# A change to a kernel

A Trainium2 kernel in Tile. Each change is traced through the code before it is run; then its result is given, and at the end why.

## The inputs

From the reference program:

~~~python
D_MODEL = 1024
BATCH = 1
SEQ = 512
DEPTH = 1
PLE_DIM = 256
EPS = 1e-6
GLA_HEADS = 4
GLA_DK = D_MODEL // 2 // GLA_HEADS
GLA_DV = D_MODEL // GLA_HEADS
GLA_RANK = 16
GLA_TAU = 16.0
GLA_CHUNK = 64
GLA_QK_W = GLA_HEADS * GLA_DK
GLA_V_W = GLA_HEADS * GLA_DV
ATT_GROUPS = ((128, 1), (512, 4), (2048, 16))
ATT_HEADS_PER_GROUP = 4
ATT_HEAD_DIM = 128
N_ATT_GROUPS = len(ATT_GROUPS)
N_ATT_HEADS = N_ATT_GROUPS * ATT_HEADS_PER_GROUP
ATT_W = ATT_HEADS_PER_GROUP * ATT_HEAD_DIM
ATT_BLOCK = 128
REL_BUCKETS = 32
REL_MAX_DIST = 2048
D_FF = 4 * D_MODEL
NEG_INF = -1e30
SPLIT_SIZES = (GLA_QK_W, GLA_QK_W, GLA_V_W, GLA_V_W, GLA_RANK,
               N_ATT_GROUPS * 3 * ATT_W, 2 * D_MODEL)
IN_COLS = sum(SPLIT_SIZES)
kernel_name = "hybrid_gla_dilated_attn_gated_block"
_drawn_inputs = setup_inputs
def setup_inputs(seed: int = 0) -> dict:
    key = jax.random.key(seed)
    ks = jax.random.split(key, 20)
    def nrm(k, shape, scale):
        return jax.random.normal(k, shape, jnp.float32) * scale
    return {
        "x": nrm(ks[0], (BATCH, SEQ, D_MODEL), 1.0),
        "p": nrm(ks[1], (DEPTH, BATCH, SEQ, PLE_DIM), 1.0),
        "ln1": 1.0 + nrm(ks[2], (DEPTH, D_MODEL), 0.02),
        "w_in": nrm(ks[3], (DEPTH, D_MODEL, IN_COLS), D_MODEL ** -0.5),
        "w_a2": nrm(ks[4], (DEPTH, GLA_RANK, GLA_QK_W), GLA_RANK ** -0.5),
        "b_a": nrm(ks[5], (DEPTH, GLA_QK_W), 0.1),
        "gla_gn": 1.0 + nrm(ks[6], (DEPTH, GLA_V_W), 0.02),
        "w_o_gla": nrm(ks[7], (DEPTH, GLA_V_W, D_MODEL), GLA_V_W ** -0.5),
        "w_o_attn": nrm(ks[8], (DEPTH, ATT_W, D_MODEL), ATT_W ** -0.5),
        "w_out": nrm(ks[9], (DEPTH, D_MODEL, D_MODEL), D_MODEL ** -0.5),
        "ln2": 1.0 + nrm(ks[10], (DEPTH, D_MODEL), 0.02),
        "w_mlp1": nrm(ks[11], (DEPTH, D_MODEL, D_FF), D_MODEL ** -0.5),
        "w_mlp2": nrm(ks[12], (DEPTH, D_FF, D_MODEL), D_FF ** -0.5),
        "ln3": 1.0 + nrm(ks[13], (DEPTH, D_MODEL), 0.02),
        "w_pp": nrm(ks[14], (DEPTH, PLE_DIM, D_MODEL), PLE_DIM ** -0.5),
        "w_pg": nrm(ks[15], (DEPTH, D_MODEL, D_MODEL), D_MODEL ** -0.5),
        "rel_bias": nrm(ks[16], (REL_BUCKETS, N_ATT_HEADS), 0.5),
        "ln_f": 1.0 + nrm(ks[17], (D_MODEL,), 0.02),
    }
def setup_inputs(seed=0):
    import zlib
    import numpy as np
    out = dict(_drawn_inputs(seed))
    spreads = {}
    factors = {'ln1': 4.029,
     'b_a': 3.896,
     'gla_gn': 8.0,
     'ln2': 12.282,
     'ln3': 200.0,
     'ln_f': 23.689,
     'rel_bias': 2.988,
     'p': 8.0,
     'w_pp': 8.0,
     'w_pg': 8.0}
    for name, (base, spread) in spreads.items():
        noise = np.random.default_rng([zlib.crc32(name.encode()), seed]).standard_normal(out[name].shape)
        drawn = base * np.exp(spread * noise) if base else spread * noise
        out[name] = __import__('jax').numpy.asarray(drawn.astype(out[name].dtype))
    for name, factor in factors.items():
        out[name] = (out[name] * factor).astype(out[name].dtype)
    return out
~~~

## The kernel

This version passes the check below. Parts that the changes do not touch are left out, as marked.

~~~python
import math
from contextlib import ExitStack
import numpy as np
import concourse.bass as bass
import concourse.tile as tile
from concourse import mybir
from concourse._compat import with_exitstack
F32 = mybir.dt.float32
F32R = mybir.dt.float32r
I32 = mybir.dt.int32
AF = mybir.ActivationFunctionType
OP = mybir.AluOpType
AX = mybir.AxisListType
PSUM = bass.MemoryType.PSUM
DRAM = bass.MemoryType.DRAM
P = 128
T = 512
D = 1024
KC = D // P
EPS = 1e-6
NEG = -1e30
HD_SCALE = 128 ** -0.5
NS = 3
GQ, GK, GV, GR, GHA, ATT, GATE = 0, 512, 1024, 2048, 3072, 3088, 7696
def att_col(g, which):
    return ATT + (g * 3 + which) * 512
QUADS = ("quad", "quadt")
def weight_units():
    u = []
    def fm(name, src, col, n, row=0):
        for j in range(n):
            u.append((f"{name}.{j}", "fm", src, row, col + j * P))
    def tm(name, src, col):
        for i in range(4):
            u.append((f"{name}.{i}", "tm", src, i * 2 * P, col))
    fm("q0", "w_in", att_col(0, 0), 4)
    u = u[NS:]
    def quad(name, src, col, kind="quad"):
        for m, k in ((0, 0), (1, 0), (1, 1), (0, 1)):
            u.append((f"{name}.A{m + 1}{k + 1}", kind, src, k, col + m * (P if kind == "quad" else 256)))
# ... lines 41 to 72 left out
UNITS = weight_units()
UNIT = {u[0]: i for i, u in enumerate(UNITS)}
STAGES = (("A11", "B11", "a"), ("S1", "T1", "c"), ("A22", "T4", "d"), ("S2", "T2", "a"), ("A12", "B21", "b"),
          ("S4", "B22", "c"), ("S3", "T3", "a"))
BEGIN = {0: (((0, 0), "a"),), 1: (((1, 1), "c"),), 2: (((1, 0), "d"),), 3: (((0, 1), "a"),)}
END = {4: (((0, 0), "b"),), 5: (((0, 1), "c"),), 6: (((1, 1), "a"), ((1, 0), "a"))}
LEAD = 5
def operand_order():
    names = []
    for name, kind, *_ in UNITS:
        if kind not in QUADS:
            names.append(name)
        elif name.endswith("A11"):
            names += [f"{name[:-3]}{a}" for a, _, _ in STAGES]
    return names
OPERANDS = operand_order()
OPERAND = {n: i for i, n in enumerate(OPERANDS)}
EARLY = {max(i - LEAD, 0): n[:-4] for n, i in OPERAND.items() if n.endswith(".A11")}
C_LN2, C_LN3, C_BA, C_GN, C_LN1, C_LO, C_N = 0, 8, 16, 20, 28, 36, 38
W0, W12 = 384, 256
NU, NW, PIECE, WAYS = 69, 5, 8, 2
NRAW = 6
NWARM = 8
@with_exitstack
def block_kernel(ctx, tc, xT, ws, pT, wts, wha, wa2, vec, lnf, rel, onehot, ident_d, mask_d, out):
    nc = tc.nc
    V, S, TE, SY, GP = nc.vector, nc.scalar, nc.tensor, nc.sync, nc.gpsimd
    const = ctx.enter_context(tc.tile_pool(name="const", bufs=1))
    st = ctx.enter_context(tc.tile_pool(name="st", bufs=2))
    wst = ctx.enter_context(tc.tile_pool(name="wst", bufs=NRAW))
    wsp = ctx.enter_context(tc.tile_pool(name="wsp", bufs=1))
    ar = ctx.enter_context(tc.tile_pool(name="ar", bufs=NU))
    mm = ctx.enter_context(tc.tile_pool(name="mm", bufs=4, space=PSUM))
    sm = ctx.enter_context(tc.tile_pool(name="sm", bufs=4, space=PSUM))
    dr = ctx.enter_context(tc.tile_pool(name="dr", bufs=1, space=DRAM))
    ctx.enter_context(tc.manual_schedule())
    def u32(name="u"):
        return ar.tile([P, T], F32, tag="u", name=name)
    def u32r(name="ur"):
        return ar.tile([P, T], F32R, tag="u", name=name)
    def mmt():
        return mm.tile([P, T], F32, tag="mm", name="mmt")
    def smt():
        return sm.tile([P, T], F32, tag="sm", name="smt")
    side, later = [], []
    pace, since = [2048], [0]
    def step(columns=None):
        if later:
            later.pop(0)()
        since[0] += columns or pace[0]
        if side and since[0] >= pace[0]:
            since[0] = (since[0] - pace[0]) % pace[0]
            g = side.pop(0)
            if next(g, "end") != "end":
                side.insert(min(WAYS - 1, len(side)), g)
    def drain():
        while side or later:
            step()
    ready, raw = {}, {}
    done = [-4]
    def load(name):
        w = wst.tile([P, 1024], F32, tag="w", name="w")
        SY.dma_start(w, wts[UNIT[name]])
        return w
    def prepare(i):
        name = OPERANDS[i]
        if i in EARLY:
            q = EARLY[i]
            w = raw[f"{q}.S1"] = load(f"{q}.A21")
            GP.dma_start(w, wts[UNIT[f"{q}.A22"]], accum_op=OP.add)
        if name in UNIT:
            raw[name] = load(name)
    def sums(i):
        q, _, what = OPERANDS[i].rpartition(".")
        if what == "S2":
            w = raw[f"{q}.S2"] = raw[f"{q}.S1"]
            V.tensor_tensor(w, w, raw[f"{q}.A11"], op=OP.add)
            w = raw[f"{q}.S3"] = raw[f"{q}.A11"]
            GP.dma_start(w, wts[UNIT[f"{q}.A21"]], accum_op=OP.add)
        elif what == "S4":
            w = raw[f"{q}.S4"] = raw[f"{q}.S2"]
            V.tensor_tensor(w, w, raw[f"{q}.A12"], op=OP.add)
    def fetch(upto):
        while done[0] < min(upto, len(OPERANDS) - 1):
            i = done[0] = done[0] + 1
            if i >= 0:
                w, hi = ready[OPERANDS[i]]
                lo = wsp.tile([P, 1024], F32R, tag="lo", name="lo", bufs=NW - 1)
                V.tensor_tensor(lo, w, hi.bitcast(F32), op=OP.subtract)
                ready[OPERANDS[i]] = (hi, lo)
            if 0 <= i + 1 < len(OPERANDS):
                w = raw[OPERANDS[i + 1]]
                hi = wsp.tile([P, 1024], F32R, tag="hi", name="hi", bufs=NW)
# ... lines 166 to 171 left out
    def weight(name, ahead=NW - 3):
        fetch(OPERAND[name] + ahead)
        return ready[name]
    def run(mms, n=PIECE, shared=False):
        for i in range(0, len(mms), n):
            for o, l, r, a, b in mms[i:i + n]:
                TE.matmul(o, lhsT=l, rhs=r, start=a, stop=b, skip_group_check=shared)
            step(PIECE * r.shape[-1])
    def three(ps, pairs):
        res, n = [], len(pairs)
        for i, ((lh, ll), (rh, rl)) in enumerate(pairs):
            res += [(ps, lh, rh, i == 0, False), (ps, lh, rl, False, False), (ps, ll, rh, False, i == n - 1)]
        return res
    def cols(t, c):
        return t[0][:, c], t[1][:, c]
    def fm(name, rhs, off=0, w=None, ps=None):
        w = w or weight(name)
        ps = ps or mmt()
        run(three(ps, [(cols(w, slice(off + i * P, off + (i + 1) * P)), rhs[i]) for i in range(len(rhs))]))
        return ps
# ... lines 192 to 207 left out
    HT = T // 2
    def halves(t):
        return slice(t * HT, (t + 1) * HT)
    def strassen(name, xo, finish, tm=False, scale=1.0, extra=None):
        bank, sums = {}, {}
        def stage(op, xname, b):
# ... lines 214 to 231 left out
        def begin(c, b):
            def go():
                sums[c] = u32()
                S.activation(sums[c], bank[b], AF.Copy, scale=-scale if c[0] else scale)
            later.insert(0, go)
        def end(c, b):
            later.append(lambda: finish(*c, sums[c], bank[b]))
        for i, s in enumerate(STAGES):
            stage(*s)
# ... lines 241 to 244 left out
            if extra:
                extra(i)
    def add(m, out, s, ps, scale=1.0):
        if scale == 1.0:
            V.tensor_tensor(out, s, ps, op=OP.subtract if m else OP.add)
        else:
            V.scalar_tensor_tensor(out=out, in0=ps, scalar=-scale if m else scale, in1=s, op0=OP.mult, op1=OP.add)
    def split_hi(x, col=None):
        hi = u32r()
        if col is None:
            S.activation(hi, x, AF.Copy)
        else:
            S.activation(hi, x, AF.Copy, scale=col)
        return hi
    def split_lo(x, hi, col=None):
        lo = u32r()
        if col is None:
            V.tensor_tensor(lo, x, hi.bitcast(F32), op=OP.subtract)
        else:
            V.scalar_tensor_tensor(out=lo, in0=x, scalar=col, in1=hi.bitcast(F32), op0=OP.mult, op1=OP.subtract)
        return hi, lo
    def split(x, col=None):
        return split_lo(x, split_hi(x, col), col)
    def split_later(x, res, j):
        def first():
            hi = split_hi(x)
            later.append(lambda: res.__setitem__(j, split_lo(x, hi)))
        later.append(first)
    def rsqrt(r, ms, n):
        v = st.tile([P, n], F32, tag=f"rv{n}", name="rv", bufs=4)
        V.tensor_scalar(v, ms, EPS, None, op0=OP.add)
        GP.tensor_tensor(r, v, mh[:, 0:n], op=OP.pow)
    def square(x):
        t = u32()
        S.activation(t, x, AF.Square, scale=1.0 / 32.0)
        return t
    def rms_tok(acc):
        ps = smt()
        for i in range(4):
            TE.matmul(ps[:, i:i + 1], lhsT=acc[:, i * P:(i + 1) * P], rhs=ones[:, 0:1], start=True, stop=True)
        r = const.tile([P, 4], F32, name="rtok", bufs=3)
        rsqrt(r, ps[:, 0:4], 4)
        return r
    def rms_gen(acc, res, wait=0, gap=0):
# ... lines 289 to 302 left out
        bc = const.tile([P, T], F32, tag="rstd", name="rstd", bufs=2)
# ... lines 304 to 306 left out
    mh = const.tile([P, 4], F32, name="mh")
    V.memset(mh, -0.5)
    warm = const.tile([P, 4], F32, name="warm")
# ... lines 310 to 318 left out
    ident = const.tile([P, P], F32, name="ident")
    SY.dma_start(ident, ident_d)
    cv = const.tile([P, C_N], F32, name="cv")
    SY.dma_start(cv, vec)
    whs = const.tile([P, KC, 32], F32, name="whs")
    SY.dma_start(whs, wha)
    ones = const.tile([P, P], F32, name="ones")
    GP.memset(ones, 1.0)
    ones_r = const.tile([P, P], F32R, name="ones_r")
    S.activation(ones_r, ones, AF.Copy)
    pw = smt()
    for _ in range(NWARM):
        TE.matmul(pw[:, 0:P], lhsT=ones, rhs=ones, start=True, stop=True)
    rst = u32()
    GP.memset(rst, 1.0)
    GP.memset(rst[:, ::64], 0.0)
    xsr = []
    acc, sq = None, None
    q0ps = [mmt() for _ in range(NS)]
    for k in range(KC):
# ... lines 339 to 342 left out
        xh = split_hi(x, ln)
        V.tensor_tensor(lo[:, c], wr[k][:, c], hi[:, c].bitcast(F32), op=OP.subtract)
        xsr.append(split_lo(x, xh, ln))
        if k == 1:
# ... lines 347 to 356 left out
    V.tensor_tensor(acc, acc, sq, op=OP.add)
# ... lines 358 to 361 left out
    mask = const.tile([P, P], I32, name="mask")
    WB = W0 + 2 * W12
    bias0, bias12 = [], []
    xn, xs, tx = [], [None] * KC, {}
    def renorm():
        for j in range(KC + 1):
            if j < KC:
                t = u32()
                V.scalar_tensor_tensor(out=t, in0=xr[j], scalar=cv[:, C_LN1 + j:C_LN1 + j + 1], in1=norm1[1],
                                       op0=OP.mult, op1=OP.mult)
                xn.append((t, split_hi(t)))
            if j:
                xs[j - 1] = split_lo(*xn[j - 1])
            yield
    def minus(o, a, b):
        V.scalar_tensor_tensor(out=o, in0=a, scalar=-1.0, in1=b, op0=OP.mult, op1=OP.subtract)
    def xsums():
        for g in range(2):
            t1, t2, t3, t4 = (u32() for _ in range(4))
            for p in range(2):
                x0, x1 = (xn[4 * g + 2 * p + k][0] for k in range(2))
                o = halves(p)
                V.tensor_tensor(t1[:, o], x0[:, halves(0)], x0[:, halves(1)], op=OP.subtract)
                minus(t2[:, o], t1[:, o], x1[:, halves(1)])
                yield
                V.tensor_tensor(t3[:, o], x1[:, halves(1)], x0[:, halves(1)], op=OP.subtract)
                minus(t4[:, o], t2[:, o], x1[:, halves(0)])
                yield
            names, ts, hi = ("T1", "T2", "T3", "T4"), (t1, t2, t3, t4), [split_hi(t1)]
            for i in range(4):
                if i < 3:
                    hi.append(split_hi(ts[i + 1]))
                tx[names[i], g] = split_lo(ts[i], hi[i])
                yield
    def xs_op(name, pr):
        if name in ("B11", "B21", "B22"):
            return cols(xs[2 * pr + int(name[1]) - 1], halves(int(name[2]) - 1))
        return cols(tx[name, pr // 2], halves(pr % 2))
    def setup():
        yield from rms_gen([acc], norm1)
        side.append(renorm())
        GP.dma_start(mask, mask_d)
        wa = u32()
# ... lines 405 to 419 left out
        V.tensor_tensor(ha, pha, norm1[1], op=OP.mult)
# ... lines 421 to 424 left out
        V.scalar_tensor_tensor(out=wb, in0=wah.bitcast(F32), scalar=cv[:, C_LO + 1:C_LO + 2], in1=wa,
                               op0=OP.mult, op1=OP.add)
        zin.extend([wb, split(ha)])
        yield
        c_dram = dr.tile([4, WB], F32, name="c_dram")
# ... lines 430 to 437 left out
        cb_dram = dr.tile([4, P, WB], F32, name="cb_dram")
# ... lines 439 to 443 left out
            def band(o, w):
                return bass.AP(tensor=base.tensor, offset=base.offset + o + 127, ap=[[WB - 1, P], [1, w]])
            bt = u32()
            bias0.append(bt[:, 0:256])
            bias12.append(bt[:, 256:512])
            GP.dma_start(bt[:, 0:256], band(0, 256))
            for g in (0, 1):
                GP.dma_start(bt[:, 256 + g * P:256 + (g + 1) * P], band(W0 + g * W12, P))
        yield
    def cm(ap):
        return ap.rearrange("p (m c) -> p c m", c=4)
    def c3(ap):
        return ap.rearrange("p (c m) -> p c m", c=4)
    def qk0_evac(ps, scale):
        o = u32()
        V.scalar_tensor_tensor(out=o, in0=ps, scalar=scale, in1=norm1[1], op0=OP.mult, op1=OP.mult)
        return o
    def qk_cls(name, scale):
        res = []
        for j in range(4):
            o, ps = u32(), fm(f"{name}.{j}", xs)
            S.activation(c3(o), cm(ps), AF.Copy, scale=scale)
            res.append(o)
        return res
    def heads(name, scale, cls=False):
        res = [u32() for _ in range(4)]
        def finish(m, t, s, ps):
            for n in range(2):
                o, a, b = res[2 * n + m], s[:, halves(n)], ps[:, halves(n)]
                if cls:
                    o, a, b = c3(o)[:, :, t * 64:(t + 1) * 64], cm(a), cm(b)
                else:
                    o = o[:, halves(t)]
                add(m, o, a, b, scale)
        strassen(name, xs_op, finish, scale=scale)
        return res
    def values(name, parts=False):
        res = {}
        def finish(m, t, s, ps):
            add(m, s, s, ps)
            res[m, t] = s
            if parts:
                split_later(s, res, (m, t))
        strassen(name, xs_op, finish, tm=True)
        return res
    def values_cls(name):
        v_dram = dr.tile([T, 512], F32, name="v_dram")
        res, left = [], [4]
        def finish(m, t, s, ps):
            add(m, s, s, ps)
            GP.dma_start(v_dram[t * HT:(t + 1) * HT, m * HT:(m + 1) * HT].rearrange("(n p) c -> p n c", n=2),
                         s.rearrange("p (n c) -> p n c", n=2))
            left[0] -= 1
            if not left[0]:
                for c in range(4):
                    v = u32()
                    GP.dma_start(v, v_dram.rearrange("(m c) f -> c m f", c=4)[c])
                    res.append(v)
        strassen(name, xs_op, finish, tm=True)
        return res
    def softmax(ps, n0, bias, nm, sums, col, prob):
        p3 = ps.rearrange("p (a k) -> p a k", a=2)
        q3 = prob.rearrange("p (a k) -> p a k", a=2)
        if n0:
            for a, s in ((0, n0), (1, 0)):
                V.tensor_tensor(q3[:, a, s:], p3[:, a, s:], bias[:, s:], op=OP.add)
                V.tensor_reduce(nm[:, col + a:col + a + 1], q3[:, a, s:], axis=AX.X, op=OP.max, negate=True)
        else:
            V.tensor_tensor(q3, p3, bias[:, None, :].to_broadcast([P, 2, 256]), op=OP.add)
            V.tensor_reduce(nm[:, col:col + 2], q3, axis=AX.X, op=OP.max, negate=True)
        def exps():
            for a, s in ((0, n0), (1, 0)):
                S.activation(q3[:, a, s:], q3[:, a, s:], AF.Exp, bias=nm[:, col + a:col + a + 1],
                             accum_out=sums[:, col + a:col + a + 1])
        later.append(exps)
    st12 = const.tile([P, 2, 16], F32, name="st12")
    st0 = const.tile([P, 2, 16], F32, name="st0")
    sn = const.tile([P, 2, 16], F32, name="sn")
    p12, p0 = [], []
    def scores12():
        for h in range(4):
            for cp in range(2):
                ps = smt()
                for a in range(2):
                    c = slice((2 * cp + a) * P, (2 * cp + a + 1) * P)
                    TE.matmul(ps[:, a * 256:a * 256 + P], lhsT=q1[h][:, c], rhs=k1[h][:, c], start=True, stop=True)
                    TE.matmul(ps[:, a * 256 + P:a * 256 + 256], lhsT=q2[h][:, c], rhs=k2[h][:, c],
                              start=True, stop=True)
                yield
                pr = u32()
                softmax(ps, 0, bias12[h], st12[:, 0, :], st12[:, 1, :], h * 4 + cp * 2, pr)
                p12.append(pr)
        done12 = []
        later.append(lambda: done12.append(1))
        while not done12:
            yield
        s_dram = dr.tile([8, T], F32, name="s_dram")
        GP.dma_start(s_dram.rearrange("r (m c) -> m r c", c=4), st12.rearrange("p s (h c) -> p (s h) c", c=4))
        s_row = u32()
        GP.dma_start(s_row[0:32, 0:P], s_dram.rearrange("r (b t) -> (r b) t", b=4))
        for _ in range(6):
            yield
        pst = smt()
        TE.transpose(pst[:, 0:32], s_row[0:32, 0:P], ident[0:32, 0:32])
        yield
        V.tensor_copy(sn.rearrange("p a b -> p (a b)"), pst[:, 0:32])
    def scores0():
        for h in range(4):
            for bp in range(2):
                ps = smt()
                for a in range(2):
                    b = 2 * bp + a
                    lo = 0 if b else P
                    TE.matmul(ps[:, a * 256 + lo:a * 256 + 256], lhsT=q0[h][:, b * P:(b + 1) * P],
                              rhs=k0[h][:, (b - 1) * P + lo:(b + 1) * P], start=True, stop=True)
                yield
                pr = u32()
                softmax(ps, P if bp == 0 else 0, bias0[h], st0[:, 0, :], st0[:, 1, :], h * 4 + bp * 2, pr)
                p0.append(pr)
    cn0 = const.tile([P, 16], F32, name="cn0")
    cc = const.tile([P, 4, 4], F32, name="cc")
    def weights():
        def small(name):
            return st.tile([P, 16], F32, tag=name, name=name, bufs=1)
        nmx, e0, e1, e2, dn, cn1 = (small(n) for n in ("nmx", "e0", "e1", "e2", "dn", "cn1"))
        V.tensor_tensor(nmx, st0[:, 0, :], sn[:, 0, :], op=OP.min)
        V.tensor_tensor(e0, nmx, st0[:, 0, :], op=OP.subtract)
        V.tensor_tensor(e1, nmx, sn[:, 0, :], op=OP.subtract)
        S.activation(e0, e0, AF.Exp)
        S.activation(e1, e1, AF.Exp)
        yield
        yield
        V.tensor_tensor(e2, e0, st0[:, 1, :], op=OP.mult)
        V.tensor_tensor(dn, e1, sn[:, 1, :], op=OP.mult)
        V.tensor_tensor(dn, dn, e2, op=OP.add)
        V.reciprocal(dn, dn)
        V.tensor_tensor(cn0, e0, dn, op=OP.mult)
        V.tensor_tensor(cn1, e1, dn, op=OP.mult)
        yield
        yield
        pct = smt()
        TE.transpose(pct[0:16, 0:P], cn1, ident)
        yield
        ct = u32()
        V.tensor_copy(ct[0:16, 0:P], pct[0:16, 0:P])
        k_dram = dr.tile([4, T], F32, name="k_dram")
        GP.dma_start(k_dram.rearrange("h (b t) -> (h b) t", b=4), ct[0:16, 0:P])
        GP.dma_start(cc, k_dram.rearrange("h (m c) -> m h c", c=4))
        for _ in range(4):
            yield
    oa = [None] * 4
    def v0_tile(b, h):
        c = b % 2 * 256 + h % 2 * P
        return v0[h // 2, b // 2][:, c:c + P]
    def pv(h):
        hs = slice(h * P, (h + 1) * P)
        def scaled(pr, col, lo):
            for a in range(2):
                V.tensor_scalar(pr[:, a * 256 + lo[a]:a * 256 + 256], pr[:, a * 256 + lo[a]:a * 256 + 256],
                                col[a], None, op0=OP.mult)
        los = [[P, 0], [0, 0], [0, 0], [0, 0]]
        prs = [p0[2 * h], p0[2 * h + 1], p12[2 * h], p12[2 * h + 1]]
        for i in range(2):
            scaled(prs[i], [cn0[:, h * 4 + i * 2 + a:h * 4 + i * 2 + a + 1] for a in range(2)], los[i])
        yield
        sbs, pt = [], None
        for i in range(5):
            if i:
                sb = u32()
                S.activation(sb[:, los[i - 1][0]:], pt[:, los[i - 1][0]:], AF.Copy)
                sbs.append(sb)
            if i == 4:
                break
            if i < 2:
                scaled(prs[2 + i], [cc[:, h, i * 2 + a:i * 2 + a + 1] for a in range(2)], los[2 + i])
            pt = smt()
            for c in range(los[i][0] // P, 4):
                TE.transpose(pt[:, c * P:(c + 1) * P], prs[i][:, c * P:(c + 1) * P], ident)
            yield
        pu = smt()
        for b in range(4):
            sb, a = sbs[b // 2], b % 2
            o = pu[:, b * P:(b + 1) * P]
            TE.matmul(o, lhsT=v0_tile(b, h), rhs=sb[:, a * 256 + P:a * 256 + 256], start=True, stop=b == 0)
            if b:
                TE.matmul(o, lhsT=v0_tile(b - 1, h), rhs=sb[:, a * 256:a * 256 + P], start=False, stop=True)
        yield
        u0 = u32()
        S.activation(u0, pu, AF.Copy)
        pu = smt()
        for c in range(4):
            sb, a = sbs[2 + c // 2], c % 2
            o = pu[:, c * P:(c + 1) * P]
            TE.matmul(o, lhsT=v1[c][:, hs], rhs=sb[:, a * 256:a * 256 + P], start=True, stop=False)
            TE.matmul(o, lhsT=v2[c][:, hs], rhs=sb[:, a * 256 + P:a * 256 + 256], start=False, stop=True)
        yield
        V.tensor_tensor(cm(u0), c3(pu), cm(u0), op=OP.add)
        split_later(u0, oa, h)
    gb_ = []
    def decay():
        for h in range(4):
            pz = smt()
            c = slice(h * P, (h + 1) * P)
            for i, r in enumerate(zin[1]):
                TE.matmul(pz, lhsT=zin[0][:, c], rhs=r, start=i == 0, stop=i == 1)
            yield
            ba = cv[:, C_BA + h:C_BA + h + 1]
            t, la, b = u32(), u32(), u32()
            S.activation(t, pz, AF.Abs, bias=ba)
            V.tensor_scalar(la, pz, ba, 0.0, op0=OP.add, op1=OP.min)
            def logs(t=t):
                S.activation(t, t, AF.Exp, scale=-1.0)
                S.activation(t, t, AF.Ln, bias=1.0)
            def scan(t=t, la=la, b=b):
                V.tensor_tensor(la, la, t, op=OP.subtract)
                V.tensor_tensor_scan(b, rst, la, 0.0, op0=OP.mult, op1=OP.add)
            later.extend([logs, scan])
            gb_.append(b)
    def v8(ap):
        return ap.rearrange("p (n c) -> p n c", c=64)
    og, ons_ = [None] * KC, [None] * 4
    def mm3(o, l, lc, r, start, stop):
        for i, (a, b) in enumerate(((0, 0), (0, 1), (1, 0))):
            TE.matmul(o, lhsT=l[a][:, lc], rhs=r[b], start=start and i == 0, stop=stop and i == 2)
    def gla(h):
        b, q, k = gb_[h], gq[h], gk[h]
        b8 = v8(b)
        e, ex, ea = u32(), u32(), u32()
        ex8, ea8 = v8(ex), v8(ea)
        S.activation(e, b, AF.Exp, scale=1.0 / 16.0)
        V.tensor_tensor(ex8[:, 0::2, :], b8[:, 0::2, 63:64].to_broadcast([P, 4, 64]), b8[:, 0::2, :],
                        op=OP.subtract)
        V.tensor_tensor(ea8[:, 1::2, :], b8[:, 1::2, 63:64].to_broadcast([P, 4, 64]), b8[:, 1::2, :],
                        op=OP.subtract)
        yield
        dec = st.tile([P, 8], F32, tag=f"dec{h}", name="dec", bufs=1)
        dab = st.tile([P, 4], F32, tag=f"dab{h}", name="dab", bufs=1)
        V.tensor_copy(dec, e[:, 63::64])
        V.tensor_tensor(q, q, e, op=OP.mult)
        for t8, n in ((ex8, 0), (ea8, 1)):
            S.activation(t8[:, n::2, :], t8[:, n::2, :], AF.Exp, scale=1.0 / 16.0)
            S.activation(t8[:, 1 - n::2, :], b8[:, 1 - n::2, :], AF.Exp, scale=-1.0 / 16.0)
        yield
        q8 = v8(q)
        qp, kx, kp = u32(), u32(), u32()
        qp8, kp8 = v8(qp), v8(kp)
        V.tensor_tensor(kx, k, ex, op=OP.mult)
        V.tensor_tensor(k, k, ea, op=OP.mult)
        V.tensor_tensor(kp8[:, 0::2, :], v8(kx)[:, 0::2, :], dec[:, 1::2, None].to_broadcast([P, 4, 64]), op=OP.mult)
        V.tensor_copy(kp8[:, 1::2, :], v8(k)[:, 1::2, :])
        yield
        V.tensor_copy(qp8[:, 0::2, :], q8[:, 0::2, :])
        V.tensor_tensor(qp8[:, 1::2, :], q8[:, 1::2, :], dec[:, 0::2, None].to_broadcast([P, 4, 64]), op=OP.mult)
        V.tensor_tensor(dab, dec[:, 0::2], dec[:, 1::2], op=OP.mult)
        at = u32()
        GP.memset(at, 0.0)
        yield
        vh = [cols(gv[h // 2][h % 2, p // 2], halves(p % 2)) for p in range(4)]
        kc = slice(0, 3 * P)
        pk = smt()
        for p in range(3):
            TE.transpose(pk[:, p * P:(p + 1) * P], kp[:, p * P:(p + 1) * P], ident)
        yield
        kt = (u32r(), u32r())
        S.activation(kt[0][:, kc], pk[:, kc], AF.Copy)
        pa = smt()
        for p in range(4):
            TE.matmul(pa[:, p * P + 64:(p + 1) * P], lhsT=kx[:, p * P:(p + 1) * P],
                      rhs=q[:, p * P + 64:(p + 1) * P], start=True, stop=True)
            TE.matmul(pa[0:64, p * P:p * P + 64], lhsT=k[:, p * P:p * P + 64],
                      rhs=q[:, p * P:p * P + 64], start=True, stop=True)
        qh = split_hi(qp)
        yield
        V.tensor_tensor(kt[1][:, kc], pk[:, kc], kt[0][:, kc].bitcast(F32), op=OP.subtract)
        at3, pa3 = (t.rearrange("p (a b) -> p a b", a=4) for t in (at, pa))
        V.copy_predicated(at3[0:64, :, 0:64], mask[0:64, None, 0:64].to_broadcast([64, 4, 64]), pa3[0:64, :, 0:64])
        S.activation(at3[0:64, :, 64:P], pa3[0:64, :, 64:P], AF.Copy)
        V.copy_predicated(at3[64:P, :, 64:P], mask[64:P, None, 64:P].to_broadcast([64, 4, 64]), pa3[64:P, :, 64:P])
        qps = split_lo(qp, qh)
        yield
        pu = smt()
        for p in range(2):
            mm3(pu[:, p * 256:(p + 1) * 256], kt, slice(p * P, (p + 1) * P), vh[p], True, True)
        ah = split_hi(at)
        yield
        atr = split_lo(at, ah)
        s = [None] + [u32() for _ in range(2)]
        s.append(s[1][:, 256:512])
        s[1], s[2] = s[1][:, 0:256], s[2][:, 0:256]
        ss = [None] + [u32r() for _ in range(3)]
        V.tensor_copy(s[1], pu[:, 0:256])
        V.scalar_tensor_tensor(out=s[2], in0=s[1], scalar=dab[:, 1:2], in1=pu[:, 256:512], op0=OP.mult, op1=OP.add)
        pu = smt()
        mm3(pu[:, 0:256], kt, slice(2 * P, 3 * P), vh[2], True, True)
        yield
        V.scalar_tensor_tensor(out=s[3], in0=s[2], scalar=dab[:, 2:3], in1=pu[:, 0:256], op0=OP.mult, op1=OP.add)
        for p in range(1, 4):
            S.activation(ss[p][:, 0:256], s[p], AF.Copy)
        yield
        for p in range(1, 4):
            V.tensor_tensor(ss[p][:, 256:512], s[p], ss[p][:, 0:256].bitcast(F32), op=OP.subtract)
        yield
        sq, r, on, po = [], [], [], []
        for half in range(2):
            sq.append(st.tile([P, 2], F32, tag="gsq", name="gsq", bufs=4))
            r.append(st.tile([P, 2], F32, tag="grs", name="grs", bufs=4))
            on.append(u32())
        def outs(half):
            po.append(smt())
            for a in range(2):
                p = 2 * half + a
                c = slice(p * P, (p + 1) * P)
                o = po[half][:, a * 256:(a + 1) * 256]
                mm3(o, atr, c, vh[p], True, p == 0)
                if p:
                    mm3(o, qps, c, (ss[p][:, 0:256], ss[p][:, 256:512]), False, True)
        def sums(half):
            for a in range(2):
                c = slice(a * 256, (a + 1) * 256)
                S.activation(on[half][:, c], po[half][:, c], AF.Square, scale=1.0 / 16.0,
                             accum_out=sq[half][:, a:a + 1])
        def scaled(half):
            for a in range(2):
                c = slice(a * 256, (a + 1) * 256)
                S.activation(on[half][:, c], po[half][:, c], AF.Copy, scale=r[half][:, a:a + 1])
        outs(0)
        yield
        sums(0)
        outs(1)
        yield
        rsqrt(r[0], sq[0], 2)
        sums(1)
        yield
        scaled(0)
        rsqrt(r[1], sq[1], 2)
        yield
        scaled(1)
        ons_[h] = on
    def gla_out(h):
        for f in range(2):
            j = 2 * h + f
            pts = smt()
            for p in range(4):
                TE.transpose(pts[:, p * P:(p + 1) * P],
                             ons_[h][p // 2][:, (p % 2) * 256 + f * P:(p % 2) * 256 + (f + 1) * P], ident)
            yield
            V.scalar_tensor_tensor(out=rg[j], in0=pts, scalar=cv[:, C_GN + j:C_GN + j + 1], in1=rg[j],
                                   op0=OP.mult, op1=OP.mult)
    def gla_split():
        for j in range(KC):
            split_later(rg[j], og, j)
            yield
    side.append(setup())
    q0t = fm("q0.3", xsr, ps=smt())
    q0 = [qk0_evac(p, HD_SCALE) for p in q0ps + [q0t]]
    k0 = [qk0_evac(fm(f"k0.{j}", xsr), 1.0) for j in range(4)]
    drain()
    side.append(scores0())
    side.append(xsums())
    q1 = qk_cls("q1", HD_SCALE)
    k1 = qk_cls("k1", 1.0)
    drain()
    q2 = heads("q2", HD_SCALE, True)
    k2 = heads("k2", 1.0, True)
    drain()
    side.append(scores12())
    side.append(decay())
    pace[0] = 3072
    v1 = values_cls("v1")
    v2 = values_cls("v2")
    drain()
    pace[0] = 2048
    side.append(weights())
    v0 = values("v0")
    drain()
    side.extend(pv(h) for h in range(4))
    gq = heads("gq", HD_SCALE)
    gk = heads("gk", 1.0)
    gv = [values("gv0", True)]
    drain()
    pace[0] = 4096
    side.extend(gla(h) for h in range(2))
    y_dram = dr.tile([KC, P, T], F32, name="y_dram")
    for j in range(KC):
        y = u32()
        S.activation(y, fm(None, oa, (j % 2) * 512, weight(f"oa.{j // 2}")), AF.Copy)
        S.dma_start(y_dram[j], y)
    rg, tb, ga = [], [], []
    def gates(name, i, res, make):
        new = [u32() for _ in range(4)]
        res.extend(new)
        def finish(m, t, s, ps):
            add(m, s, s, ps)
            later.append(lambda: make([4 * i + 2 * n + m for n in range(2)], [new[2 * n + m][:, halves(t)] for n in range(2)], s, t))
        strassen(f"{name}{i}", xs_op, finish)
    def silu(js, outs, s, t):
        g = u32()
        S.activation(g, s, AF.Sigmoid)
        def mult():
            for n in range(2):
                V.tensor_tensor(outs[n], s[:, halves(n)], g[:, halves(n)], op=OP.mult)
        later.append(mult)
    def sigmoid(js, outs, s, t):
        for n in range(2):
            S.activation(outs[n], s[:, halves(n)], AF.Sigmoid)
    def flush():
        while later:
            later.pop(0)()
    gates("r", 0, rg, silu)
    flush()
    side.extend(gla_out(h) for h in range(2))
    gv.append(values("gv1", True))
    flush()
    side.extend(gla(h) for h in range(2, 4))
    gates("r", 1, rg, silu)
    flush()
    side.extend(gla_out(h) for h in range(2, 4))
    for i in range(2):
        gates("gb", i, tb, sigmoid)
    def merge(j):
        y = u32()
        GP.dma_start(y, y_dram[j])
        def mult():
            V.tensor_tensor(tb[j], tb[j], y, op=OP.mult)
        return mult
    flush()
    later.extend(merge(j) for j in range(KC))
    for i in range(2):
        gates("ga", i, ga, sigmoid)
        if i == 0:
            side.append(gla_split())
    drain()
    pace[0] = 2048
    mix = [None] * KC
    for j in range(KC):
        py = fm(f"og.{j}", og)
        V.tensor_tensor(ga[j], py, ga[j], op=OP.mult)
        V.tensor_tensor(tb[j], tb[j], ga[j], op=OP.add)
        if j < KC - 1:
            split_later(tb[j], mix, j)
        else:
            mix[j] = split(tb[j])
    drain()
    xx = []
    for j in range(KC):
        t = u32()
        GP.dma_start(t, xT[j * P:(j + 1) * P, :])
        xx.append(t)
    def normed(j, col, res, acc):
        x, c = xx[j], cv[:, col + j:col + j + 1]
        def first():
            hi, sq = split_hi(x, c), square(x)
            def second():
                res[j] = split_lo(x, hi, c)
                if j:
                    V.tensor_tensor(acc[0], acc[0], sq, op=OP.add)
                else:
                    acc.append(sq)
            later.append(second)
        later.append(first)
    acc1, norm2 = [], []
    blk, xop = [None, None], {}
    def operand(name, g, x):
        xop[name, g] = split(x)
    def x1_tile(j):
        x, c = xx[j], cv[:, C_LN2 + j:C_LN2 + j + 1]
        g, p, k = j // 4, j % 4 // 2, j % 2
        def first():
            if blk[g] is None:
                blk[g] = [[u32(), u32()], [u32(), u32()]]
            for t in range(2):
                V.tensor_scalar(blk[g][k][t][:, halves(p)], x[:, halves(t)], c, None, op0=OP.mult)
            sq = square(x)
            if j:
                V.tensor_tensor(acc1[0], acc1[0], sq, op=OP.add)
            else:
                acc1.append(sq)
        def left():
            (b11, b12), _ = blk[g]
            operand("B11", g, b11)
            t1 = u32()
            V.tensor_tensor(t1, b11, b12, op=OP.subtract)
            operand("T1", g, t1)
            blk[g].append(t1)
        names, srcs, his = ("T4", "T2", "B21", "B22", "T3"), [], []
        def sums():
            (_, b12), (b21, b22), t1 = blk[g]
            t2, t3, t4 = u32(), u32(), u32()
            minus(t2, t1, b22)
            minus(t4, t2, b21)
            his.append(split_hi(t4))
            V.tensor_tensor(t3, b22, b12, op=OP.subtract)
            srcs.extend((t4, t2, b21, b22, t3))
        def splits(i):
            def go():
                if i < 4:
                    his.append(split_hi(srcs[i + 1]))
                xop[names[i], g] = split_lo(srcs[i], his[i])
            return go
        return [first] + {2: [left], 3: [sums] + [splits(i) for i in range(5)]}.get(j % 4, [])
    for j in range(KC):
        ps = fm(f"wo.{j}", mix)
        V.tensor_tensor(xx[j], xx[j], ps, op=OP.add)
        later.extend(x1_tile(j))
    while len(later) > 5:
        step()
    side.append(rms_gen(acc1, norm2, 6, 2))
    hid = [None] * 32
    def x1_op(name, pr):
        return cols(xop[name, pr // 2], halves(pr % 2))
    def quad(q):
        def finish(m, t, s, ps):
            add(m, s, s, ps)
            def scale():
                o = s.rearrange("p (n t) -> p n t", n=2)
                V.scalar_tensor_tensor(out=o, in0=o, scalar=0.0,
                                       in1=norm2[1][:, None, halves(t)].to_broadcast([P, 2, HT]),
                                       op0=OP.max, op1=OP.mult)
            def act():
                for n in range(2):
                    j = 4 * q + 2 * n + m
                    if hid[j] is None:
                        hid[j] = u32()
                    S.activation(hid[j][:, halves(t)], s[:, halves(n)], AF.Square)
            later.extend([scale, act])
        def extra(i):
            if i in (3, 4):
                later.append(lambda: hid_split(i - 3))
        strassen(f"m1q{q}", x1_op, finish, extra=extra if q == 7 else None)
    hs = {}
    def hid_split(k):
        if k < 32:
            hs[k] = split(hid[k])
    for q in range(8):
        quad(q)
        if q == 0 and not norm2:
            drain()
    for k in (2, 3):
        hid_split(k)
    drain()
    x2s, acc2 = [None] * KC, []
    pt, lnb = [], []
    for sub in range(2):
        pss = [mmt() if sub == 0 else smt() for _ in range(4)]
        for kk in range(16):
            wh, wl = weight(f"m2s{sub}.{kk}")
            mms = []
            for k in (2 * kk, 2 * kk + 1):
                xh, xl = hs.pop(k)
                for o in range(4):
                    c = slice((k % 2) * 512 + o * P, (k % 2) * 512 + (o + 1) * P)
                    mms += [(pss[o], wh[:, c], xh, k == 0, False), (pss[o], wh[:, c], xl, False, False),
                            (pss[o], wl[:, c], xh, False, k == 31)]
            run(mms)
            for k in (2 * kk + 4, 2 * kk + 5):
                hid_split(k if k < 32 or sub else k - 32)
            if sub == 1 and kk == 8:
                for k in range(2):
                    t = u32()
                    GP.dma_start(t, pT[k * P:(k + 1) * P, :])
                    pt.append(split(t))
                for g in range(2):
                    t = u32()
                    GP.dma_start(t, lnf[:, g * 512:(g + 1) * 512].to_broadcast([P, 512]))
                    lnb.append(t)
        for o in range(4):
            j = 4 * sub + o
            V.tensor_tensor(xx[j], xx[j], pss[o], op=OP.add)
            normed(j, C_LN3, x2s, acc2)
    while later:
        step()
    pps = []
    def evac_pp(tt, ps):
        t = u32()
        S.activation(t, ps, AF.Copy)
        pps.append(t)
    x2t, rt3 = [], []
    def to_tokens():
        for g in range(2):
# ... lines 1023 to 1026 left out
            for tt in range(4):
# ... lines 1028 to 1033 left out
                yield
    side.append(to_tokens())
    for g in range(2):
        tmaj(f"pp{g}", pt, evac_pp)
    ss2 = const.tile([P, 12], F32, name="ss2")
    sp2 = const.tile([P, 4], F32, name="sp2")
    fr = const.tile([P, 4], F32, name="fr")
    def gated(ps, i, c, tt, col):
        n = c.stop - c.start
        sg = u32()
        S.activation(sg[:, 0:n], ps[:, 0:n], AF.Sigmoid, scale=rt3[0][:, tt:tt + 1])
        V.tensor_tensor(sg[:, 0:n], sg[:, 0:n], pps[i][:, c], op=OP.mult)
        V.tensor_tensor(x2t[i][:, c], x2t[i][:, c], sg[:, 0:n], op=OP.add)
        S.activation(sg[:, 0:n], x2t[i][:, c], AF.Square, scale=1.0 / 32.0, accum_out=ss2[:, col:col + 1])
    def evac_pg0(tt, ps):
        if len(x2t) < 8:
            drain()
        gated(ps, tt, slice(0, 512), tt, tt)
        V.tensor_scalar(sp2[:, tt:tt + 1], ss2[:, tt:tt + 1], EPS, None, op0=OP.add)
        V.tensor_tensor(x2t[tt], x2t[tt], lnb[0], op=OP.mult)
    def scale_out(tt, col):
        V.tensor_scalar(sp2[:, tt:tt + 1], ss2[:, col:col + 1], sp2[:, tt:tt + 1], None, op0=OP.add)
        GP.tensor_tensor(fr[:, tt:tt + 1], sp2[:, tt:tt + 1], mh[:, 0:1], op=OP.pow)
        o = u32()
        S.activation(o, x2t[tt], AF.Copy, scale=fr[:, tt:tt + 1])
        S.dma_start(out[tt * P:(tt + 1) * P, 0:512], o)
    def put(tt, c):
        n = c.stop - c.start
        o = u32()
        V.scalar_tensor_tensor(out=o[:, 0:n], in0=x2t[4 + tt][:, c], scalar=fr[:, tt:tt + 1], in1=lnb[1][:, c],
                               op0=OP.mult, op1=OP.mult)
        SY.dma_start(out[tt * P:(tt + 1) * P, 512 + c.start:512 + c.stop], o[:, 0:n])
    def evac_pg1(tt, ps):
        gated(ps, 4 + tt, slice(0, 512), tt, 4 + tt)
        scale_out(tt, 4 + tt)
        put(tt, slice(0, 512))
# ... lines 1070 to 1083 left out
def _bucket(n):
    max_exact = 16
    nf = np.maximum(n, 1).astype(np.float32)
    large = max_exact + (np.log(nf / max_exact) / np.log(2048 / max_exact) * 16).astype(np.int32)
    large = np.minimum(large, 31)
    return np.where(n < max_exact, n, large).astype(np.int32)
def _onehot():
    o = np.zeros((33, W0 + 2 * W12), np.float32)
    j = np.arange(W0)
    d = 255 - j
    row = np.where((d >= 0) & (d <= 128), _bucket(np.maximum(d, 0)), 32)
    o[row, j] = 1.0
    j = np.arange(W12)
    d = 127 - j
    b4 = _bucket(np.maximum(d, 0) * 4)
    o[np.where(d >= 0, b4, 32), W0 + j] = 1.0
    o[np.where((d >= 0) & (d % 4 == 0), b4, 32), W0 + W12 + j] = 1.0
    return o
def _layout(inputs):
# ... lines 1103 to 1122 left out
    wa2 = np.tile(f["w_a2"][0], (8, 1))
    vec = np.concatenate([v.reshape(-1, P).T for v in (f["ln2"][0], f["ln3"][0],
                                                       f["b_a"][0], f["gla_gn"][0], f["ln1"][0])]
                         + [np.tile(np.repeat(np.float32([[0, 1], [1, -1]]), 16, axis=0), (4, 1))], axis=1)
# ... lines 1127 to 1143 left out
def kernel(**inputs):
# ... lines 1145 to 1148 left out
    for name, a in _layout(inputs).items():
        arrays[f"in_{name}_dram"] = a
        args.append(nc.dram_tensor(f"in_{name}_dram", a.shape, mybir.dt.from_np(a.dtype), kind="ExternalInput").ap())
    args.append(nc.dram_tensor("out_0_dram", (T, D), F32, kind="ExternalOutput").ap())
# ... lines 1153 to 1157 left out
~~~

## The check

Each version is built for the chip and then run in the instruction-level simulator with its race detector on. The run must end, and the outputs must be finite and agree with the reference within bounds. A version can fail by a data race, a semaphore race, a deadlock, NaN or inf, wrong values, a read of memory that it has not written, or a refusal by the build. The simulator fills memory that was never written with NaN and refuses most reads of bytes that still belong to an earlier tile. Tile gives a tile its slot at its first write; tiles of one tag take their slots in the order in which the code first writes them, while other ready work may be reordered; a deadlock over slots is found when the kernel is built.

## Change 1, to the kernel above

~~~diff
--- before.py
+++ after.py
@@ -641,6 +641,7 @@
         split_later(u0, oa, h)
     gb_ = []
     def decay():
+        ts, las = [], []
         for h in range(4):
             pz = smt()
             c = slice(h * P, (h + 1) * P)
@@ -648,17 +649,23 @@
                 TE.matmul(pz, lhsT=zin[0][:, c], rhs=r, start=i == 0, stop=i == 1)
             yield
             ba = cv[:, C_BA + h:C_BA + h + 1]
-            t, la, b = u32(), u32(), u32()
+            t, la = u32(), u32()
             S.activation(t, pz, AF.Abs, bias=ba)
             V.tensor_scalar(la, pz, ba, 0.0, op0=OP.add, op1=OP.min)
-            def logs(t=t):
-                S.activation(t, t, AF.Exp, scale=-1.0)
-                S.activation(t, t, AF.Ln, bias=1.0)
-            def scan(t=t, la=la, b=b):
-                V.tensor_tensor(la, la, t, op=OP.subtract)
-                V.tensor_tensor_scan(b, rst, la, 0.0, op0=OP.mult, op1=OP.add)
-            later.extend([logs, scan])
-            gb_.append(b)
+            ts.append(t)
+            las.append(la)
+            yield
+        for t in ts:
+            S.activation(t, t, AF.Exp, scale=-1.0)
+            yield
+        for t in ts:
+            S.activation(t, t, AF.Ln, bias=1.0)
+            yield
+        for t, la in zip(ts, las):
+            V.tensor_tensor(la, la, t, op=OP.subtract)
+            V.tensor_tensor_scan(t, rst, la, 0.0, op0=OP.mult, op1=OP.add)
+            gb_.append(t)
+            yield
     def v8(ap):
         return ap.rearrange("p (n c) -> p n c", c=64)
     og, ons_ = [None] * KC, [None] * 4
@@ -807,7 +814,6 @@
     k2 = heads("k2", 1.0, True)
     drain()
     side.append(scores12())
-    side.append(decay())
     pace[0] = 3072
     v1 = values_cls("v1")
     v2 = values_cls("v2")
@@ -816,7 +822,9 @@
     side.append(weights())
     v0 = values("v0")
     drain()
+    pace[0] = 3072
     side.extend(pv(h) for h in range(4))
+    side.append(decay())
     gq = heads("gq", HD_SCALE)
     gk = heads("gk", 1.0)
     gv = [values("gv0", True)]
~~~

### Trace

1. The hunks.
 - `decay` head: adds the lists `ts`, `las`.
 - `decay` body: `t, la = u32(), u32()`, with no `b`. The closures `logs` and `scan` go, and a `yield` follows the two evacuations of `pz`. Three loops follow: Exp on `t`, Ln on `t`, then subtract into `la` and scan into `t`, with `gb_.append(t)`. This touches tag "u" (`NU` = 69) and tag "sm" (4 banks).
 - Main: `side.append(decay())` leaves the `v1`/`v2` phase.
 - Main: before the `pv` generators `pace[0]` becomes 3072, and `decay` is queued after them.

2. Does the arithmetic survive the lost `b`? For one h, `t` = |z+ba| and `la` = min(z+ba, 0). Then `t` becomes exp(-t), then ln(t+1). `la` becomes `la - t`, and the scan reads `rst` and `la` and writes `t`. The old `t` was last read by the subtract, one line earlier. The scan's output is neither of its inputs, so no overlapping in-place access appears. `gb_` receives `ts[0]`..`ts[3]` in order h = 0..3, which is the head order `gla(h)` indexes.

3. Are the operands legal? `S.activation(t, pz, AF.Abs, bias=ba)` and the `V.tensor_scalar` are unchanged. Exp and Ln work SBUF to SBUF in place. The scan has one SBUF output and two SBUF inputs starting at partition 0, so the different-quadrant condition on the Trainium skill's VectorE page is not met. Each loop `yield` only places instructions in the code. ScalarE and VectorE hand `t` to each other through tracked tiles, and Tile supplies those waits.

4. Is `gb_` full before it is read? `gla` is queued after `gv = [values("gv0", True)]` and `drain()`. `drain` loops `while side or later`, and a step without columns adds exactly `pace[0]`, so every pass advances a generator. `decay` has 8 yields in its first loop and 4 in each of three more, hence 21 calls with the ending one; all of them finish there. The first `gla` call comes later, so `gb_[0]` and `gb_[1]` exist.

5. Do the inputs stay alive? `zin` was built in `setup()`, drained long before: `wb` plus the pair from `split(ha)`, 3 tiles. `rst` is kept for the scan. With release after the last accessor, they simply hold slots longer. Parts of `setup` are left out, but the printed `zin.extend([wb, split(ha)])` names what is kept.

6. PSUM. `pz` is written, then read by two instructions in the next call, before the next `pz`. Two generators alternate at most (`WAYS` = 2). A `pv` holds at most one unread bank across a yield: `pt` is read at the next call before a new `smt()`, and so is `pu`. So decay plus `pv` needs about two of the four "sm" banks.

7. Slots: the serious question is whether slower `pv` and later `decay` exceed 69 tiles of tag "u". Standing tiles at the start of `gq`: `xs` 8 pairs = 16, `tx` 4 names x 2 groups x 2 = 16, `rst` 1, `p0` 8, `p12` 8, `v0` 4, `v1` 4, `v2` 4, `zin` 3. Total 64. The old version held four `b` tiles in place of three `zin` tiles and `rst`, that is 64 too.

8. The earlier phase. At the start of `v1`: 33 (`xs`, `tx`, `rst`) + `q1,k1,q2,k2` 16 + `p0` 8 + bias tiles 4 + `zin` 3 = 64. `scores12` now takes every side call, so heads are released sooner. Each head frees four q/k tiles and a bias tile and adds two `pr`. Two calls into the phase, one `pr` and one sum give 66, and then it falls. In `v0`: 33 + 16 + 3 + 8 + 4 + `ct` 1 = 65, and the old count was 65 too.

9. A `pv` has 8 calls. Call 1 scales in place. Calls 2 to 5 each end by transposing one `prs[i]`, its last read; calls 3 to 6 each take one `sb`. Net per head: -1 after call 2 and still -1 after call 5. Call 6 touches 0, then falls to -2 when the first `pu` has read two `sb`. Call 7 ends near -3, and after `split_later` the head stands at -2. It never exceeds its start.

10. Pace. One Strassen stage has 4 K tiles x 2 outputs x 3 products x 256 columns = 6144, which at 3072 is about two side calls, one per alternating head. `stage` is left out; a larger padded count would only give more calls. `gq` sums add 1, 2, 3, 4 after stages 0 to 3. `END[4]` writes `res[0]` and `res[2]` before its sum dies, a momentary 6. By then both heads have had call 5: 64 - 2 + 6 = 68. During stage 5 the addition is 5, and call 6 on one head gives 64 - 1 + 0 + 5 = 68. After stage 6: about 64 - 6 + 6 = 64. All below 69.

11. `gk`. Base: 64 + `gq` 4 - 2 x 2 - 2 (the two `v0` tiles that only `pv(0)` and `pv(1)` read) = 62. Call 8 of `pv(0)` falls in `gq` stage 6 and that of `pv(1)` in stage 0, so `pv(2)` and `pv(3)` run one stage late, with call 4 of `pv(3)` at stage 4. There 62 - 2 + 6 = 66, and call 6 in stage 6 gives about 65. This is still inside.

12. `gv0`. The heads finish around stage 1, and `v0`, `v1`, `v2` die. Left: 33 + `oa` 8 + `gq` 4 + `gk` 4 + `zin` 3 = 52. `decay` then adds 8 (`ts`, `las`) over stages 2 to 5, and its fourth pair of matmuls frees the 3 `zin` tiles: 57. `values` goes from 4 sums to 8 hi/lo tiles, a momentary 9 or so: 66. Four `la` die in the scans, and 4 `t` remain for `gla`, as many as the old `b`.

13. Could delayed `later` entries tie up the "mm" banks? `END` closures join the tail, `BEGIN` closures the head. The first head's `split_later` entry is appended at the last step of `gq`, ahead of the two `END[6]` entries, and holds those back by one step; the second head's is appended in `gk` stage 0 behind them and does not. The last two come in `gv0` stages 0 and 1, at least three stages before any `END`. Decay's own eight `later` entries are gone, so the queue is no longer than it was.

14. Forecast. No operand, ordering or initialisation fault is found. The riskiest access is the first write of `res[0]`/`res[2]` at `END[4]`, where a 70th slot would deadlock the build. The last reads in `TE.transpose(pt[:, c * P:(c + 1) * P], prs[i]...` keep the count at 68. The remaining doubt is a tile held by unseen lines. The version is expected to pass.

Verdict before the run: it passes the check (chance of passing: 77 in 100).

### Result

The version passed the check.

## Why change 1 passed

A near version deadlocked:

~~~text
DeadlockException: Deadlock detected!
Tile u_2310 (needed by I-2643, InstTensorScalarPtr from kernel.py::251) is waiting for a slot of tag 'u' (without tag= or offset=, a tile's tag is its name) of pool 'ar' (bufs=69); all of that tag's slots are held by u_135, u_1587, u_1612, u_1640, u_1662, u_1690, u_1718, u_1835, u_1837, u_1839, u_1841, u_2053, u_2055, u_2057, u_2059, u_2121, u_2161, u_2191, u_2227, u_2309, u_2311, u_2379, u_2380, u_2415, u_2455, u_2465, u_2466, u_2555, u_2556, u_2567, u_756, u_784, u_823, u_860, u_888, u_928, ur_1003, ur_1005, ur_1007, ur_1017, ur_1019, ur_1029, ur_1031, ur_1034, ur_2633, ur_420, ur_451, ur_45 [cut]
[cut]
~~~

From that version to this one:

~~~diff
--- before.py
+++ after.py
@@ -663,8 +663,7 @@
             yield
         for t, la in zip(ts, las):
-            b = u32()
             V.tensor_tensor(la, la, t, op=OP.subtract)
-            V.tensor_tensor_scan(b, rst, la, 0.0, op0=OP.mult, op1=OP.add)
-            gb_.append(b)
+            V.tensor_tensor_scan(t, rst, la, 0.0, op0=OP.mult, op1=OP.add)
+            gb_.append(t)
             yield
     def v8(ap):
@@ -825,7 +824,6 @@
     drain()
     pace[0] = 3072
-    side.append(pv(0))
+    side.extend(pv(h) for h in range(4))
     side.append(decay())
-    side.extend(pv(h) for h in range(1, 4))
     gq = heads("gq", HD_SCALE)
     gk = heads("gk", 1.0)
~~~

The tag "u" pool is the tight place: `NU` is 69, and 64 tiles stand when `gq` starts (`xs` 16, `tx` 16, `rst` 1, `p0` and `p12` 16, `v0`, `v1`, `v2` 12, `zin` 3). A Strassen product briefly adds 6: four sums plus `res[0]` and `res[2]`. That would be 70, so there is room only if the side work has freed a tile by then. `side.extend(pv(h) for h in range(4))` before `side.append(decay())` ensures that: with `WAYS` 2 the heads run in pairs, no head rises above its start, and by the trace's count each stands one below it at that peak, while `decay` must wait until a head place is free late on.

The near version queued `decay` second, so it alternated with `pv(0)` in `gq`. It then held `t` and `la` for each head evacuated, while most `p0` and `p12` tiles still waited. The held list likely shows three such pairs, by their consecutive numbers (`u_2379` and `u_2380`, `u_2465` and `u_2466`, `u_2555` and `u_2556`). It also holds `u_2309` and `u_2311`, which fit `res[0]` and `res[2]`, so the awaited `u_2310` fits `res[1]`, first written at `END[6]`. With `zin` freed by the fourth pair of matmuls, `pv(0)` at -2, and two sums and two results of the product, 64 - 3 - 2 + 6 + 4 = 69 slots are taken, and `res[1]` would be the 70th. The message names an `InstTensorScalarPtr` at the `V.scalar_tensor_tensor` in `add`, likely for a `gq` result tile, since `gk` uses scale 1.0. The `b` of that version is probably not to blame: its scans come after 16 earlier `decay` calls. The deciding rule, no slot without a release, comes from the message.

On a chip. No chip run of this version is shown, and a pass in the simulator leaves that open.

The trace in hindsight. Steps 9 to 12 decided it together: the `pv` profile that never exceeds its start, the peak of 68 against 69, and `decay` entering only when `v0`, `v1`, `v2` die. Recounted, the 64 at the start of `gq`, 52, 57, 66 and the 21 calls of `decay` all hold. Steps 10 to 13 rest on `stage` and `strassen`, partly left out, for calls per stage and the moment that `later` entries run, so their exact peaks are estimates. The pass settles the doubt about an unseen tile for this order of queueing; it does not confirm 68 as the true peak. The trace did not ask what order of the generators would break, though step 12 shows why the order matters.

To carry over. When a side generator that keeps tiles is moved in a queue beside others over a nearly full tag, recount the live tiles at each peak with the generators that actually run together, since those that free tiles may have to go before the one that holds them.
